# A change to a kernel

A Trainium2 kernel in raw Bass. Each change is traced through the code before it is run; then its result is given, and at the end why.

## The inputs

From the reference program:

~~~python
D_MODEL = 1024
BATCH = 1
SEQ = 4096
DEPTH = 1
CHUNK = 64
D_MIX = D_MODEL
SB_HEADS = 8
SB_HEAD_DIM = 64
SB_WIDTH = SB_HEADS * SB_HEAD_DIM
LRU_WIDTH = D_MIX - SB_WIDTH
LRU_BLOCKS = 8
LRU_BLOCK_W = LRU_WIDTH // LRU_BLOCKS
CONV_W = 4
RG_C = 8.0
Q_BLOCK = 128
N_GROUPS = 4
EXPERTS_PER_GROUP = 8
N_EXPERTS = N_GROUPS * EXPERTS_PER_GROUP
TOP_K_FINE = 2
D_EXPERT = 512
EPS = 1e-6
IN_COLS = 3 * SB_WIDTH + 2 * LRU_WIDTH
kernel_name = "hymba_stickbreak_rglru_hiermoe"
_drawn_inputs = setup_inputs
def setup_inputs(seed: int = 0) -> dict:
    key = jax.random.key(seed)
    ks = jax.random.split(key, 24)
    f32 = jnp.float32
    nrm = lambda k, shp, fan: jax.random.normal(k, shp, f32) * (fan ** -0.5)
    u_dec = jax.random.uniform(ks[10], (LRU_WIDTH,), f32, 0.9, 0.999)
    a0 = u_dec ** (1.0 / RG_C)
    lam = jnp.log(a0) - jnp.log1p(-a0)
    return {
        "x": jax.random.normal(ks[0], (BATCH, SEQ, D_MODEL), f32),
        "norm1_g": 1.0 + 0.05 * jax.random.normal(ks[1], (D_MODEL,), f32),
        "w_in": nrm(ks[2], (D_MODEL, IN_COLS), D_MODEL),
        "conv_w": nrm(ks[3], (CONV_W, LRU_WIDTH), CONV_W),
        "conv_b": 0.02 * jax.random.normal(ks[4], (LRU_WIDTH,), f32),
        "w_rgate": nrm(ks[5], (LRU_BLOCKS, LRU_BLOCK_W, LRU_BLOCK_W), LRU_BLOCK_W),
        "b_rgate": 0.02 * jax.random.normal(ks[6], (LRU_WIDTH,), f32),
        "w_igate": nrm(ks[7], (LRU_BLOCKS, LRU_BLOCK_W, LRU_BLOCK_W), LRU_BLOCK_W),
        "b_igate": 0.02 * jax.random.normal(ks[8], (LRU_WIDTH,), f32),
        "lam": lam,
        "sb_norm_g": 1.0 + 0.05 * jax.random.normal(ks[9], (SB_WIDTH,), f32),
        "lru_norm_g": 1.0 + 0.05 * jax.random.normal(ks[11], (LRU_WIDTH,), f32),
        "w_out": nrm(ks[12], (D_MIX, D_MODEL), D_MIX),
        "norm2_g": 1.0 + 0.05 * jax.random.normal(ks[13], (D_MODEL,), f32),
        "w_group": nrm(ks[14], (D_MODEL, N_GROUPS), D_MODEL),
        "b_group": 0.01 * jax.random.normal(ks[15], (N_GROUPS,), f32),
        "w_fine": nrm(ks[16], (D_MODEL, N_EXPERTS), D_MODEL),
        "b_fine": 0.01 * jax.random.normal(ks[17], (N_EXPERTS,), f32),
        "w_e_gate": nrm(ks[18], (N_EXPERTS, D_MODEL, D_EXPERT), D_MODEL),
        "w_e_up": nrm(ks[19], (N_EXPERTS, D_MODEL, D_EXPERT), D_MODEL),
        "w_e_down": nrm(ks[20], (N_EXPERTS, D_EXPERT, D_MODEL), D_EXPERT),
        "final_g": 1.0 + 0.05 * jax.random.normal(ks[21], (D_MODEL,), f32),
    }
def setup_inputs(seed=0):
    import zlib
    import numpy as np
    out = dict(_drawn_inputs(seed))
    spreads = {}
    factors = {'b_rgate': 6.326, 'b_igate': 5.089, 'b_group': 58.7, 'b_fine': 5.428}
    for name, (base, spread) in spreads.items():
        noise = np.random.default_rng([zlib.crc32(name.encode()), seed]).standard_normal(out[name].shape)
        drawn = base * np.exp(spread * noise) if base else spread * noise
        out[name] = __import__('jax').numpy.asarray(drawn.astype(out[name].dtype))
    for name, factor in factors.items():
        out[name] = (out[name] * factor).astype(out[name].dtype)
    return out
~~~

## The kernel

This version passes the check below. Parts that the changes do not touch are left out, as marked.

~~~python
from contextlib import ExitStack
import numpy as np
import concourse.bass as bass
from concourse import mybir
F32 = mybir.dt.float32
F32R = mybir.dt.float32r
BF16 = mybir.dt.bfloat16
I32 = mybir.dt.int32
U32 = mybir.dt.uint32
ALU = mybir.AluOpType
ACT = mybir.ActivationFunctionType
AX = mybir.AxisListType
P = 128
D = 1024
S = 4096
DC = D // P
GT = 512
NG = S // GT
TT = GT // P
NT = S // P
HD = 64
W_SB = 512
W_LRU = 512
NP = W_SB // P
MIX_TOP = 229344
# ... lines 26 to 32 left out
DE = 512
FC = DE // P
# ... lines 35 to 40 left out
PIECES = 4
MASKED = -1e30
VALID, LATER = S, 2 * S
ROW = 512
def alloc(nc, ctx):
# ... lines 46 to 54 left out
    sb = lambda name, shape, dt=F32, align=32: ctx.enter_context(nc.sbuf_tensor(name, shape, dt, align_bytes=align))
    ps = lambda name, shape, dt=F32: ctx.enter_context(nc.psum_tensor(name, shape, dt))
    return sb, ps, sem
def hold(engine, k, semaphore, value):
    engine.wait_ge(semaphore, value)
    engine.sem_inc(k.passed, 1)
def f32(ap):
    return ap.bitcast(F32)
class Constants:
    def __init__(self, nc, k, io, sem):
        self.nc, self.k, self.io = nc, k, io
# ... lines 66 to 80 left out
    def load_gain(self, sp):
        with self.nc.allow_non_contiguous_dma(reason="4 KB, once"):
            sp.dma_start(self.k.g_norm1[:], self.io.norm1_g.rearrange("(c p) -> p c", p=P)).then_inc(self.gain_loaded, 16)
    def load_others(self, sp):
        k, io = self.k, self.io
        with self.nc.allow_non_contiguous_dma(reason="parameters of a few KB, once"):
            col = lambda v: v.rearrange("(c p) -> p c", p=P)
            for dst, src in ((k.g_mix[:, 0:NP], io.sb_norm_g), (k.g_mix[:, NP:2 * NP], io.lru_norm_g),
# ... lines 89 to 93 left out
class NormedGroups:
    def __init__(self, nc, k, io, sb, ps, sem, tag):
        self.nc, self.k, self.io = nc, k, io
        self.x = sb(tag + "x", [P, TT, D])
        self.junk = sb(tag + "junk", [P, D])
        self.sumsq = sb(tag + "sumsq", [P, TT])
        self.rinv = sb(tag + "rinv", [P, TT])
        self.rms = sb(tag + "rms", [P, TT])
        self.hi = sb(tag + "u_hi", [P, DC, GT], F32R, ROW)
        self.lo = sb(tag + "u_lo", [P, DC, GT], F32R, ROW)
        self.tr = [ps(f"{tag}tr{i}", [P, GT]) for i in range(2)]
        self.x_loaded = [sem(f"{tag}x_loaded{t}") for t in range(TT)]
        self.squared = sem(tag + "squared")
        self.rms_ready = sem(tag + "rms_ready")
        self.rinv_ready = sem(tag + "rinv_ready")
        self.x_scaled = sem(tag + "x_scaled")
        self.transposed = sem(tag + "transposed")
        self.hi_ready = sem(tag + "hi_ready")
        self.lo_ready = sem(tag + "lo_ready")
# ... lines 113 to 115 left out
    def load_after(self, sp, G):
        hold(sp, self.k, self.transposed, G * DC + DC)
        self.load(sp, G + 1)
    def norm(self, act, G):
# ... lines 120 to 127 left out
        nc.scalar.activation(self.rms[:], self.sumsq[:], ACT.Sqrt, scale=1.0 / D,
                             bias=self.k.eps[:]).then_inc(self.rms_ready, 1)
    def scale(self, dve, G):
        dve.wait_ge(self.rms_ready, G + 1)
        self.nc.vector.reciprocal(self.rinv[:], self.rms[:]).then_inc(self.rinv_ready, 1)
        dve.wait_ge(self.rinv_ready, G + 1)
        for t in range(TT):
# ... lines 135 to 149 stand in the diff
            act.wait_ge(self.transposed, G * DC + c + 1)
            nc.scalar.activation(self.hi[:, c, :], self.tr[c % 2][:], ACT.Copy,
                                 scale=self.k.g_norm1[:, c:c + 1]).then_inc(self.hi_ready, 1)
    def low(self, dve, G, chunks=range(DC)):
        nc = self.nc
        for c in chunks:
            dve.wait_ge(self.hi_ready, G * DC + c + 1)
            nc.vector.scalar_tensor_tensor(self.lo[:, c, :], self.tr[c % 2][:], self.k.g_norm1[:, c:c + 1],
                                           f32(self.hi[:, c, :]), ALU.mult, ALU.subtract).then_inc(self.lo_ready, 1)
    def product(self, pe, G, bank, weights, col, chunks):
        nc = self.nc
        for c in chunks:
            pe.wait_ge(self.lo_ready, G * DC + c + 3)
            for n, (w, u) in enumerate(((weights.hi, self.hi), (weights.hi, self.lo), (weights.lo, self.hi))):
                last = nc.tensor.matmul(bank[:], w[:, c, col:col + P], u[:, c, :],
# ... lines 165 to 172 stand in the diff
            for bank, col in zip(banks, cols):
# ... lines 174 to 181 stand in the diff
        self.arrived = [sem(f"{tag}w_arrived{i}") for i in range(depth)]
    def load(self, sp, c):
        i = c % self.depth
        sp.dma_start(self.raw[:, i, :], self.src[c * P:(c + 1) * P, :]).then_inc(self.arrived[i], 16)
class SplitWeights:
    def __init__(self, nc, src, cols, sb, sem, tag, gain=None, ahead=None):
        self.nc, self.gain = nc, gain
        self.hi = sb(tag + "w_hi", [P, DC, cols], F32R, ROW)
        self.lo = sb(tag + "w_lo", [P, DC, cols], F32R, ROW)
        self.source = ahead or RawWeights(nc, src, cols, sb(tag + "w_raw", [P, 2, cols]), sem, tag)
        self.raw, self.arrived, self.depth = self.source.raw, self.source.arrived, self.source.depth
        self.high_ready = sem(tag + "w_high_ready")
        self.low_ready = sem(tag + "w_low_ready")
    def load(self, sp, chunks=range(DC)):
        for c in chunks:
            if c >= self.depth:
                sp.wait_ge(self.low_ready, c - self.depth + 1)
            self.source.load(sp, c)
    def factor(self, c):
        return 1.0 if self.gain is None else self.gain[:, c:c + 1]
    def high(self, act, chunks=range(DC)):
        for c in chunks:
            act.wait_ge(self.arrived[c % self.depth], 16 * (c // self.depth + 1))
            self.nc.scalar.activation(self.hi[:, c, :], self.raw[:, c % self.depth, :], ACT.Copy,
                                      scale=self.factor(c)).then_inc(self.high_ready, 1)
    def low(self, dve, chunks=range(DC)):
        for c in chunks:
            dve.wait_ge(self.high_ready, c + 1)
            self.nc.vector.scalar_tensor_tensor(self.lo[:, c, :], self.raw[:, c % self.depth, :], self.factor(c),
                                                f32(self.hi[:, c, :]), ALU.mult, ALU.subtract).then_inc(self.low_ready, 1)
def first_high(act, weights, ug):
    for c in range(DC):
        weights.high(act, [c])
        ug.high(act, 0, [c])
def first_low(dve, weights, ug):
    for c in range(DC):
        weights.low(dve, [c])
        ug.low(dve, 0, [c])
class StoredGroups:
    def __init__(self, nc, io, hi, lo, early, banks, sem):
        self.nc, self.io, self.hi, self.lo, self.early, self.banks = nc, io, hi, lo, early, banks
        self.early_loaded, self.sixth_loaded = sem("v_early_loaded"), sem("v_sixth_loaded")
        self.odd_loaded, self.tail_loaded = sem("v_odd_loaded"), sem("v_tail_loaded")
        self.sixth = None
    def load(self, sp, G, first, last, dst_hi, dst_lo, loaded):
        for dst, src in ((dst_hi, self.io.u_hi), (dst_lo, self.io.u_lo)):
            rows = src[first * P:last * P, G * GT:(G + 1) * GT].rearrange("(c p) s -> p c s", p=P)
            sp.dma_start(f32(dst), rows).then_inc(loaded, 16)
# ... lines 230 to 233 left out
    def load_odd(self, sp, G):
        self.load(sp, G, 0, 6, self.hi[:, 0:6, :], self.lo[:, 0:6, :], self.odd_loaded)
    def load_tail(self, sp, G):
        self.load(sp, G, 6, DC, self.hi[:, 6:DC, :], self.lo[:, 6:DC, :], self.tail_loaded)
    def chunk(self, odd, c):
        if odd or c >= 6:
            return self.hi[:, c, :], self.lo[:, c, :]
# ... lines 241 to 250 left out
    def product(self, pe, odd, bank, weights, col, chunks, first=0, last=DC - 1):
        for c in chunks:
            hi, lo = self.chunk(odd, c)
            for n, (w, u) in enumerate(((weights.hi, hi), (weights.hi, lo), (weights.lo, hi))):
                end = self.nc.tensor.matmul(bank[:], w[:, c, col:col + P], u,
                                            start=(c == first and n == 0), stop=(c == last and n == 2))
        return end
    def leading_products(self, pe, i, odd, banks, weights, cols, done):
        for c in range(DC):
            self.arrive(pe, i, odd, c)
            pe.wait_ge(weights.low_ready, c + 1)
            for bank, col in zip(banks, cols):
                end = self.product(pe, odd, bank, weights, col, [c])
                if c == DC - 1:
                    end.then_inc(done, 1)
def qkv(nc, k, io, ug, const, next_weights, groups):
    with ExitStack() as outer:
        sb, ps, sem = alloc(nc, outer)
        weights = SplitWeights(nc, io.w_in[:, 0:3 * W_SB], 3 * W_SB, sb, sem, "qkv_")
# ... lines 270 to 276 stand in the diff
            dv = sb("qkv_dv", [P, NP, GT])
            st_dv = [sb(f"qkv_st_dv{i}", [P, GT]) for i in range(2)]
# ... lines 279 to 282 left out
            dv_ready = sem("qkv_dv_ready")
            v_carried = sem("qkv_v_carried")
            dv_transposed = sem("qkv_dv_transposed")
            dv_staged = sem("qkv_dv_staged")
            dv_stored = [sem(f"qkv_dv_stored{i}") for i in range(2)]
            qk_done = sem("qkv_qk_done")
            qk_high = sem("qkv_qk_high")
            qk_low = sem("qkv_qk_low")
# ... lines 291 to 302 stand in the diff
                for j in range(lead, NP):
                    pe.wait_ge(qk_low, G * 8 + j + 1)
                    ug.product(pe, G, out[j], weights, 2 * W_SB + j * P, range(DC)).then_inc(v_done, 1)
# ... lines 306 to 313 stand in the diff
                        ug.product(pe, G, out[j], weights, W_SB + j * P, range(DC)).then_inc(qk_done, 1)
                    else:
                        ug.product(pe, G, out[j], weights, W_SB + j * P, range(DC // 2))
                        if not last:
# ... lines 318 to 324 stand in the diff
                ug.first_transposes(pe, 0)
                pe_group(pe, 0, False, NP)
# ... lines 327 to 329 left out
            def split_high(act, G, m):
                act.wait_ge(qk_done, G * 8 + m + 1)
                act.wait_ge(qk_stored[m % 4], G * 64 + (m // 4) * 32 + 32)
                nc.scalar.activation(st_hi[m % 4][:], out[m % 4][:], ACT.Copy).then_inc(qk_high, 1)
# ... lines 334 to 340 stand in the diff
                for j in range(NP):
                    act.wait_ge(v_done, G * NP + j + 1)
                    act.wait_ge(v_carried, G * NP + j + 1)
                    nc.scalar.activation(v[:, j, 1:GT + 1], out[j][:], ACT.Copy).then_inc(v_copied, 1)
                    if j == 1 and not last:
# ... lines 346 to 353 stand in the diff
                split_high(act, G, 7)
            @block.scalar
            def _(act):
                act.wait_ge(const.filled, 1)
                ug.norm(act, 0)
                act.wait_ge(const.gain_loaded, 16)
                first_high(act, weights, ug)
# ... lines 361 to 364 left out
            def split_low(dve, G, m):
                dve.wait_ge(qk_high, G * 8 + m + 1)
                nc.vector.tensor_tensor(st_lo[m % 4][:], out[m % 4][:], f32(st_hi[m % 4][:]),
                                        ALU.subtract).then_inc(qk_low, 1)
            def dve_group(dve, G, first, last):
                if not first:
                    ug.low(dve, G, range(2, DC))
                for j in range(NP):
                    dve.wait_ge(v_copied, G * NP + j + 1)
                    dve.wait_ge(dv_transposed, G * NP + j + 1)
                    nc.vector.tensor_tensor(dv[:, j, :], v[:, j, 0:GT], v[:, j, 1:GT + 1],
                                            ALU.subtract).then_inc(dv_ready, 1)
                    nc.vector.tensor_copy(k.v_last[:, bass.ds(G * TT + j * NT, TT)], v[:, j, P::P])
                    dve.wait_ge(dv_ready, G * NP + j + 1)
# ... lines 379 to 387 left out
            def _(dve):
                nc.vector.memset(v[:], 0.0).then_inc(v_zeroed, 1)
                dve.wait_ge(v_zeroed, 1)
                dve.sem_inc(v_carried, NP)
                dve.sem_inc(ug.lo_ready, 2)
                dve.sem_inc(qk_low, 4)
                dve.sem_inc(dv_transposed, NP)
                dve.sem_inc(dv_staged, 2)
# ... lines 396 to 402 left out
                nc.vector.tensor_copy(k.ident_r[:], k.ident[:]).then_inc(const.filled, 1)
                dve.wait_ge(const.filled, 2)
            def store_qk(sp, G, m):
                dst_hi, dst_lo = (io.q_hi, io.q_lo) if m < 4 else (io.k_hi, io.k_lo)
                hold(sp, k, qk_low, G * 8 + m + 5)
                rows = slice((m % 4) * P, (m % 4 + 1) * P)
                sp.dma_start(dst_hi[rows, bass.ds(G * GT, GT)], f32(st_hi[m % 4][:])).then_inc(qk_stored[m % 4], 16)
                sp.dma_start(dst_lo[rows, bass.ds(G * GT, GT)], f32(st_lo[m % 4][:])).then_inc(qk_stored[m % 4], 16)
            def store_dv(sp, G, j):
                hold(sp, k, dv_staged, G * NP + j + 3)
                dst = io.dv[bass.ds(G * GT, GT), j * P:(j + 1) * P].rearrange("(b p) c -> p b c", p=P)
                sp.dma_start(dst, st_dv[j % 2][:].rearrange("p (b c) -> p b c", b=TT)).then_inc(dv_stored[j % 2], 16)
# ... lines 415 to 417 left out
            def store_rows(sp, G):
                hold(sp, k, ug.lo_ready, G * DC + DC + 2)
                for dst, src in ((io.u_hi, ug.hi), (io.u_lo, ug.lo)):
                    rows = dst[:, bass.ds(G * GT, GT)].rearrange("(c p) s -> p c s", p=P)
                    sp.dma_start(rows, f32(src[:])).then_inc(u_stored, 16)
            def sp_group(sp, G, last):
# ... lines 424 to 426 left out
                if last:
                    sp.wait_ge(ug.transposed, NG * DC)
# ... lines 429 to 434 left out
            def _(sp):
# ... lines 436 to 439 left out
                ug.load(sp, 0)
# ... lines 441 to 452 left out
                for s in dv_stored:
                    sp.wait_ge(s, 16 * (2 * NG + 1))
def lru(nc, k, io, ahead, groups):
    with ExitStack() as outer:
        sb, ps, sem = alloc(nc, outer)
        weights = SplitWeights(nc, io.w_in[:, 3 * W_SB:], 2 * W_LRU, sb, sem, "lru_", ahead=ahead)
        groups.sixth = sb("lru_sixth", [P, 2, GT], F32R, ROW)
        gates = sb("lru_gates", [P, 2, NL, HD])
        slope = sb("lru_slope", [P, NL])
        neg_slope = sb("lru_neg_slope", [P, NL])
        with ExitStack() as ctx:
            sb, ps, sem = alloc(nc, ctx)
# ... lines 465 to 467 left out
            out = [ps(f"lru_out{i}", [P, GT]) for i in range(4)]
            gate_out = [[ps(f"lru_gate_out{i}", [P, GT]) for i in range(2)], groups.banks]
# ... lines 470 to 504 left out
            def half_of(half):
                return slice(half * HD, (half + 1) * HD)
# ... lines 507 to 512 left out
            def _(sp):
# ... lines 514 to 519 left out
                for n, src in enumerate((io.w_rgate, io.w_igate)):
                    for half in range(2):
                        lanes = slice(64 * half, 64 * half + 64)
# ... lines 523 to 545 left out
            def pe_gates(pe, G, j):
# ... lines 547 to 551 left out
                for n in range(2):
                    for half in range(2):
                        lanes, there = half_of(half), half_of(half ^ n)
# ... lines 555 to 744 left out
    rows = {0: NG - 1, NG - 1: 0}.get(G, G) if isinstance(G, int) else G
# ... lines 746 to 753 left out
    scale = HD ** -0.5
    with ExitStack() as ctx:
        sb, ps, sem = alloc(nc, ctx)
        k_hi, k_lo, q_hi, q_lo = (([main[:, g * GT:(g + 1) * GT] for g in range(NG - 1)] + [k.chunk[:, i, :]])
                                  for i, main in enumerate(sb("att_" + n, [P, S - GT], F32R, ROW) for n in ("k_hi", "k_lo", "q_hi", "q_lo")))
        dv = sb("att_dv", [P, NT, P])
# ... lines 760 to 1003 left out
def mix(nc, k, io, raw_weights):
    with ExitStack() as outer:
        sb, ps, sem = alloc(nc, outer)
        weights = SplitWeights(nc, io.w_out, D, sb, sem, "mix_", gain=k.g_mix, ahead=raw_weights)
        with ExitStack() as ctx:
            sb, ps, sem = alloc(nc, ctx)
            RING = 4
# ... lines 1011 to 1035 left out
            tr = [ps(f"mix_tr{i}", [P, GT]) for i in range(2)]
# ... lines 1037 to 1040 left out
            hi_ready = sem("mix_hi_ready")
            sq_ready = sem("mix_sq_ready")
            lo_ready = sem("mix_lo_ready")
# ... lines 1044 to 1055 left out
            u2_ready = sem("mix_u2_ready")
            u2_transposed = sem("mix_u2_transposed")
            u2_t_ready = sem("mix_u2_t_ready")
# ... lines 1059 to 1102 left out
            def select(dve, G):
# ... lines 1104 to 1124 left out
                for c in range(TOPK):
# ... lines 1126 to 1129 left out
                    link(V.scalar_tensor_tensor(s_eq[:], s_eq[:], -2.0 * NE, along(NE), ALU.mult, ALU.add))
                    link(V.tensor_reduce(first, s_eq[:], AX.X, ALU.min))
                    link(V.tensor_tensor(found[:], s_eq[:], spread(first, NE), ALU.is_equal))
                    if c == 0:
                        link(V.scalar_tensor_tensor(s_fine[:], s_hot[:], 3 * MASKED, s_fine[:], ALU.mult, ALU.add))
                link(V.tensor_tensor(k.both[:, bass.ds(G * TT * NE, TT * NE)].rearrange("p (t e) -> p t e", e=NE),
                                     s_hot[:], s_eq[:], ALU.add))
                link(V.tensor_tensor(k.dist[:, bass.ds(G * TT, TT)], s_top[1][:], s_top[0][:], ALU.subtract))
# ... lines 1138 to 1147 left out
                    nc.gpsimd.tensor_tensor(sq4[:, t % 2, :, :], halves[:, :, 0, :], halves[:, :, 1, :], ALU.add).then_inc(sq4_ready, 1)
            @block.gpsimd
            def _(pool):
# ... lines 1151 to 1161 stand in the diff
                pe.wait_ge(logits_ready, T + 1)
                for c in range(DC):
                    last = nc.tensor.matmul(logits[:], u2_t[:, t % 2, c, :], w_router[:, c, :],
                                            start=(c == 0), stop=(c == DC - 1))
                last.then_inc(logits_done, 1)
            def pe_sums(pe, T, t):
                pe.wait_ge(sq4_ready, T + 1)
                pe.wait_ge(rms_ready, T + 1)
                for half in range(2):
                    end = nc.tensor.matmul(sums[:, half:half + 1], sq4[:, t % 2, half, :], k.ones[:], start=True, stop=True)
                end.then_inc(sums_done, 1)
            def pe_first_tile(pe):
                pe.wait_ge(lo_ready, 1)
                for half in range(2):
                    for n in range(2):
                        pe.wait_ge((half_ready, h_ready)[half], n + 1)
                    for c in range(half * NP, half * NP + NP):
                        pe.wait_ge(weights.low_ready, c + 1)
                        for n in range(2):
                            for m, (a, w) in enumerate(((hi, weights.hi), (lo, weights.hi), (hi, weights.lo))):
                                end = nc.tensor.matmul(half_out[half][n][:], a[:, 0, c, :], w[:, c, n * GT:(n + 1) * GT],
                                                       start=(c == half * NP and m == 0),
                                                       stop=(c == half * NP + NP - 1 and m == 2))
                            if c == half * NP + NP - 1:
                                end.then_inc((first_done, second_done)[half], 1)
                    if half == 0:
                        pe_sums(pe, 0, 0)
            def pe_group(pe, G, first, last):
                for t in range(RING):
# ... lines 1191 to 1195 left out
                    pe.wait_ge(lo_ready, T + 1)
                    for half in range(2):
                        for n in range(2):
                            pe.wait_ge((half_ready, h_ready)[half], T * 2 + n + 1)
                            for c in range(half * NP, half * NP + NP):
                                for m, (a, w) in enumerate(((hi, weights.hi), (lo, weights.hi), (hi, weights.lo))):
                                    end = nc.tensor.matmul(half_out[half][n][:], a[:, t, c, :],
# ... lines 1203 to 1205 left out
                            end.then_inc((first_done, second_done)[half], 1)
# ... lines 1207 to 1219 left out
            def act_hi(act, G, t):
# ... lines 1221 to 1223 left out
                nc.scalar.activation(hi[:, t, :, :], raw[t], ACT.Copy).then_inc(hi_ready, 1)
# ... lines 1225 to 1227 left out
                nc.scalar.activation(sq[:, t % 2, :, :], raw[t], ACT.Square).then_inc(sq_ready, 1)
            def act_u2_t(act, T, t):
# ... lines 1230 to 1236 stand in the diff
                    T = G * RING + t
                    act.wait_ge(sums_done, T + 3)
                    act.wait_ge(rinv_ready, T + 1)
                    nc.scalar.activation(rms[:], sums[:], ACT.Sqrt, scale=1.0 / W_SB, bias=k.eps[:]).then_inc(rms_ready, 1)
# ... lines 1241 to 1249 left out
                    nc.scalar.activation(u2[:, t, :], h[:, t, :], ACT.Square, accum_out=sum2[:]).then_inc(squared, 1)
                    act.wait_ge(squared, T + 2)
                    act.wait_ge(rinv2_ready, T + 1)
                    nc.scalar.activation(rms2[:], sum2[:], ACT.Sqrt, scale=1.0 / D, bias=k.eps[:]).then_inc(rms2_ready, 1)
            @block.scalar
            def _(act):
                act_hi(act, 0, 0)
                weights.high(act, range(2))
# ... lines 1258 to 1262 left out
            def dve_low(dve, G, t):
                T = G * RING + t
                dve.wait_ge(hi_ready, T + 1)
                nc.vector.tensor_tensor(lo[:, t, :, :], raw[t], f32(hi[:, t, :, :]), ALU.subtract).then_inc(lo_ready, 1)
# ... lines 1267 to 1269 left out
            def dve_group(dve, G, first, last):
                for t in range(RING):
# ... lines 1272 to 1278 left out
                    for n in range(2):
                        cols = slice(n * GT, (n + 1) * GT)
                        dve.wait_ge(first_done, T * 2 + n + 1)
                        nc.vector.scalar_tensor_tensor(h[:, t, cols], half_out[0][n][:], rinv[:, 0:1], x[:, t, cols],
                                                       ALU.mult, ALU.add).then_inc(half_ready, 1)
# ... lines 1284 to 1287 left out
                    for n in range(2):
# ... lines 1289 to 1291 left out
                        nc.vector.scalar_tensor_tensor(h[:, t, cols], half_out[1][n][:], rinv[:, 1:2], h[:, t, cols],
                                                       ALU.mult, ALU.add).then_inc(h_ready, 1)
# ... lines 1294 to 1319 left out
class ExpertWeights:
# ... lines 1321 to 1323 left out
        self.chunks = [DC, DC, FC]
        self.raw = sb("ew_raw", [P, MATRICES, WM])
        self.hi = sb("ew_hi", [P, MATRICES, WM], F32R, ROW)
        self.lo = sb("ew_lo", [P, MATRICES, WM], F32R, ROW)
# ... lines 1328 to 1338 left out
    def high(self, act, m, e):
        act.wait_ge(self.loaded[m], e * 16 + 16)
        for i in range(PIECES):
            cols = slice(i * WM // PIECES, (i + 1) * WM // PIECES)
            self.nc.scalar.activation(self.hi[:, m, cols], self.raw[:, m, cols], ACT.Copy).then_inc(self.high_ready[m], 1)
    def low(self, engine, m, e, pieces=range(PIECES)):
        for i in pieces:
            cols = slice(i * WM // PIECES, (i + 1) * WM // PIECES)
            engine.wait_ge(self.high_ready[m], e * PIECES + i + 1)
            engine.tensor_tensor(self.lo[:, m, cols], self.raw[:, m, cols], f32(self.hi[:, m, cols]),
                                 ALU.subtract).then_inc(self.low_ready[m], 1)
    def passes(self, a_hi, a_lo, m, chunks, col):
        row = WM // self.chunks[m]
# ... lines 1352 to 1356 left out
        sb, ps, sem = alloc(nc, ctx)
# ... lines 1358 to 1367 left out
        sums = sb("rt_sums", [P, 2, NE * NT])
# ... lines 1369 to 1392 left out
        weights = k.weights
# ... lines 1394 to 1522 left out
def experts(nc, k, io):
    with ExitStack() as ctx:
        sb, ps, sem = alloc(nc, ctx)
        weights = k.weights
# ... lines 1527 to 1530 left out
        xg = sb("ex_xg", [P, D])
        x_hi, x_lo = sb("ex_x_hi", [P, DC, P], F32R, ROW), sb("ex_x_lo", [P, DC, P], F32R, ROW)
        silu = sb("ex_silu", [P, DE])
        hidden = sb("ex_hidden", [P, DE])
        h_hi, h_lo = sb("ex_h_hi", [P, FC, P], F32R, ROW), sb("ex_h_lo", [P, FC, P], F32R, ROW)
        y = sb("ex_y", [P, D])
        gate, up = ps("ex_gate", [P, DE]), ps("ex_up", [P, DE])
        h_tr = [ps(f"ex_h_tr{i}", [P, GT])[:, 0:2 * P] for i in range(2)]
        x_tr = [ps(f"ex_x_tr{i}", [P, GT]) for i in range(2)]
# ... lines 1540 to 1542 left out
        gathered = k.x_gathered
        x_transposed = [sem(f"ex_x_transposed{i}") for i in range(2)]
        x_hi_ready = [sem(f"ex_x_hi_ready{i}") for i in range(2)]
        x_lo_ready = [sem(f"ex_x_lo_ready{i}") for i in range(2)]
        gate_done, up_done = sem("ex_gate_done"), sem("ex_up_done")
        silu_ready = sem("ex_silu_ready")
        hidden_ready = sem("ex_hidden_ready")
        h_transposed = [sem(f"ex_h_transposed{i}") for i in range(2)]
        h_hi_ready = [sem(f"ex_h_hi_ready{i}") for i in range(2)]
        h_lo_ready = sem("ex_h_lo_ready")
# ... lines 1553 to 1571 left out
        def _(pool):
            def x_index(T):
                nc.gpsimd.tensor_copy(index["x"][:], k.ids[:, 0, bass.ds(T, 1)]).then_inc(index_ready, 1)
            def gather_x():
                pool.indirect_dma_start(out=xg[:], out_offset=None, in_=io.u2,
                                        in_offset=bass.IndirectOffsetOnAxis(ap=index["x"][:], axis=0)).then_inc(gathered, 16)
# ... lines 1578 to 1599 left out
                nc.gpsimd.tensor_copy(index["first"][:], k.ids[:, 1, bass.ds(T, 1)]).then_inc(first_index_ready, 1)
# ... lines 1601 to 1630 left out
            free_out(T + 1)
            scatter_first(T + 1)
            scatter_later(T + 1)
# ... lines 1634 to 1649 stand in the diff
            last.then_inc(gate_done, 1)
        def up_product(pe, e):
            pe.wait_ge(weights.high_ready[1], e * PIECES + PIECES)
            for n, (a, x, w) in enumerate(weights.passes(x_hi, x_lo, 1, range(DC), 0)):
                if n == 2 * DC:
                    pe.wait_ge(weights.low_ready[1], e * PIECES + PIECES)
# ... lines 1656 to 1674 stand in the diff
                        pe.wait_ge(weights.low_ready[2], e * PIECES + PIECES)
                    last = nc.tensor.matmul(down[n][:], h, w, start=(i == 0), stop=(i == 3 * FC - 1))
                last.then_inc(down_done[n], 1)
        @block.tensor
        def _(pe):
            pe.wait_ge(gathered, 16)
# ... lines 1681 to 1684 left out
            pe.wait_ge(gathered, 32)
            transpose_x(pe)
            n = tiles(pe)
            with pe.Fori(1, n) as T:
                e = expert(pe, T)
                pe.wait_ge(silu_ready, T)
# ... lines 1691 to 1697 stand in the diff
            transpose_hidden(pe, n)
            down_product(pe, n, expert(pe, n - 1))
# ... lines 1700 to 1724 stand in the diff
        def square_results(act, T):
            for half in range(2):
# ... lines 1727 to 1732 left out
            nc.scalar.activation(rms[:], total[:], ACT.Sqrt, scale=1.0 / D, bias=k.eps[:]).then_inc(rms_ready, 1)
        @block.scalar
        def _(act):
            x_high(act, 0)
            e, last = expert(act, 0), last_tile(act, 0)
            with act.If_eq(last, 1):
                act.wait_ge(gate_done, 1)
                weights.high(act, 0, e + 1)
# ... lines 1741 to 1743 left out
            with act.If_eq(last, 1):
                weights.high(act, 1, e + 1)
            def act_tile(T, finish):
# ... lines 1747 to 1756 left out
                act.wait_ge(hidden_ready, T)
# ... lines 1758 to 1770 left out
        def multiply(dve, T):
            dve.wait_ge(silu_ready, T + 1)
            dve.wait_ge(up_done, T + 1)
            nc.vector.tensor_tensor(hidden[:], silu[:], up[:], ALU.mult).then_inc(hidden_ready, 1)
        def add_results(dve, T):
            dve.wait_ge(h_gathered, T * 16)
            dve.wait_ge(out_ready, T + 1)
            for n in range(2):
                cols = slice(n * GT, (n + 1) * GT)
                dve.wait_ge(down_done[n], T + 1)
                nc.vector.scalar_tensor_tensor(y[:, cols], down[n][:], k.slot_weight[:, bass.ds(T - 1, 1)], acc[:, cols],
                                               ALU.mult, ALU.add).then_inc(y_ready[n], 1)
# ... lines 1783 to 1835 left out
def routed_experts(nc, k, io):
    with ExitStack() as ctx:
        sb, ps, sem = alloc(nc, ctx)
        k.weights = ExpertWeights(nc, k, io, sb, sem)
# ... lines 1840 to 1845 left out
    io.q_hi, io.q_lo = scratch("q_hi", [W_SB, S]), scratch("q_lo", [W_SB, S])
    io.k_hi, io.k_lo = scratch("k_hi", [W_SB, S]), scratch("k_lo", [W_SB, S])
    io.dv = scratch("dv", [S, W_SB])
    io.u_hi, io.u_lo = scratch("u_hi", [D, S]), scratch("u_lo", [D, S])
    io.mix_t = scratch("mix_t", [D, S])
    io.h = scratch("h", [S, D])
    io.u2 = scratch("u2", [S, D])
    with ExitStack() as ctx:
        sb, ps, sem = alloc(nc, ctx)
# ... lines 1855 to 1860 left out
        k.ident, k.ident_r = sb("ident", [P, P]), sb("ident_r", [P, P], F32R)
        k.rest, k.ones_bf, k.ones = sb("rest", [P, P], BF16), sb("ones_bf", [P, P], BF16), sb("ones", [P, 1])
        k.g_norm1, k.g_mix = sb("g_norm1", [P, DC]), sb("g_mix", [P, DC])
# ... lines 1864 to 1869 left out
        ahead = nc.alloc_sbuf_tensor_at("mix_raw_a", [P, 2, DC, P], F32, offset=MIX_TOP - 2 * D * 4)
# ... lines 1871 to 1882 left out
                lru_raw = RawWeights(nc, io.w_in[:, 3 * W_SB:], 2 * W_LRU, raw, sem_front, "lru_")
# ... lines 1884 to 1891 left out
        k.first = sb("first", [P, TOPK, NT])
        k.both = sb("both", [P, NT * NE], BF16)
# ... lines 1894 to 1906 left out
    io, arrays = Names(), {}
# ... lines 1908 to 1914 left out
        io.__dict__[name] = ap
    io.out = nc.dram_tensor("out", (batch * S, D), F32, kind="ExternalOutput").ap()
# ... lines 1917 to 1919 left out
~~~

## The check

Each version is built for the chip and then run in the instruction-level simulator with its race detector on. The run must end, and the outputs must be finite and agree with the reference within bounds. A version can fail by a data race, a semaphore race, a deadlock, NaN or inf, wrong values, a read of memory that it has not written, or a refusal by the build. The simulator fills memory that was never written with NaN and refuses most reads of bytes that still belong to an earlier tile.

## Change 1, to the kernel above

~~~diff
--- before.py
+++ after.py
@@ -135,15 +135,22 @@
             dve.wait_ge(self.x_loaded[t], G * 16 + 16)
             self.nc.vector.tensor_scalar(self.x[:, t, :], self.x[:, t, :], self.rinv[:, t:t + 1], None,
                                          ALU.mult).then_inc(self.x_scaled, 1)
-    def transpose(self, pe, G, c):
-        nc = self.nc
+    def transpose_half(self, c, t, half):
+        lanes = slice(half * HD, (half + 1) * HD)
+        return self.nc.tensor.transpose(self.tr[c % 2][:, t * P + half * HD:t * P + (half + 1) * HD],
+                                        self.x[lanes, t, c * P:(c + 1) * P], self.k.ident[lanes, lanes])
+    def transpose_pair(self, pe, G, c):
         if c == 0:
-            pe.wait_ge(self.x_scaled, G * TT + TT)
-        pe.wait_ge(self.lo_ready, G * DC + c + 1)
+            hold(pe, self.k, self.x_scaled, G * TT + TT)
+        hold(pe, self.k, self.lo_ready, G * DC + c + 2)
         for t in range(TT):
-            last = nc.tensor.transpose(self.tr[c % 2][:, t * P:(t + 1) * P], self.x[:, t, c * P:(c + 1) * P],
-                                       self.k.ident[:])
-        last.then_inc(self.transposed, 1)
+            self.transpose_half(c, t, 0)
+            self.transpose_half(c + 1, t, 1)
+        for t in range(TT):
+            first = self.transpose_half(c, t, 1)
+            second = self.transpose_half(c + 1, t, 0)
+        first.then_inc(self.transposed, 1)
+        second.then_inc(self.transposed, 1)
     def high(self, act, G, chunks=range(DC)):
         nc = self.nc
         for c in chunks:
@@ -165,8 +172,7 @@
                                         start=(c == 0 and n == 0), stop=(c == DC - 1 and n == 2))
         return last
     def first_transposes(self, pe, G):
-        self.transpose(pe, G, 0)
-        self.transpose(pe, G, 1)
+        self.transpose_pair(pe, G, 0)
     def leading_products(self, pe, G, banks, weights, cols, done):
         for c in range(DC):
             pe.wait_ge(weights.low_ready, c + 1)
@@ -174,8 +180,8 @@
                 last = self.product(pe, G, bank, weights, col, [c])
                 if c == DC - 1:
                     last.then_inc(done, 1)
-            if c + 2 < DC:
-                self.transpose(pe, G, c + 2)
+            if c % 2 == 0 and c + 2 < DC:
+                self.transpose_pair(pe, G, c + 2)
 class RawWeights:
     def __init__(self, nc, src, cols, raw, sem, tag, depth=2):
         self.nc, self.src, self.raw, self.depth = nc, src, raw, depth
@@ -270,7 +276,7 @@
         with ExitStack() as ctx:
             sb, ps, sem = alloc(nc, ctx)
             out = [ps(f"qkv_out{i}", [P, GT]) for i in range(4)]
-            dv_tr = [ps(f"qkv_dv_tr{i}", [P, GT]) for i in range(2)]
+            dv_tr = ps("qkv_dv_tr", [P, 2, 2, TT, HD])
             st_hi = [sb(f"qkv_st_hi{i}", [P, GT], F32R) for i in range(4)]
             st_lo = [sb(f"qkv_st_lo{i}", [P, GT], F32R) for i in range(4)]
             v = sb("qkv_v", [P, NP, GT + 1])
@@ -291,12 +297,15 @@
             qk_stored = [sem(f"qkv_qk_stored{i}") for i in range(4)]
             block = ctx.enter_context(nc.Block())
             def pe_dv(pe, G, j):
-                pe.wait_ge(dv_ready, G * NP + j + 1)
-                pe.wait_ge(dv_staged, G * NP + j + 1)
-                for b in range(TT):
-                    last = nc.tensor.transpose(dv_tr[j % 2][:, b * P:(b + 1) * P],
-                                               dv[:, j, b * P:(b + 1) * P], k.ident[:])
-                last.then_inc(dv_transposed, 1)
+                hold(pe, k, dv_ready, G * NP + j + 2)
+                hold(pe, k, dv_staged, G * NP + j + 2)
+                for jj in (j, j + 1):
+                    for b in range(TT):
+                        for half in range(2):
+                            lanes = slice(half * HD, (half + 1) * HD)
+                            last = nc.tensor.transpose(dv_tr[:, half, jj % 2, b, :],
+                                                       dv[lanes, jj, b * P:(b + 1) * P], k.ident[lanes, lanes])
+                last.then_inc(dv_transposed, 2)
             def pe_group(pe, G, last, lead=LEAD):
                 pe.wait_ge(qk_low, G * 8 + lead)
                 ug.leading_products(pe, G, out[:lead], weights, [2 * W_SB + j * P for j in range(lead)], v_done)
@@ -306,8 +315,8 @@
                 for j in range(NP):
                     pe.wait_ge(v_copied, G * NP + j + 1)
                     ug.product(pe, G, out[j], weights, j * P, range(DC)).then_inc(qk_done, 1)
-                    if j > 0:
-                        pe_dv(pe, G, j - 1)
+                    if j == 2:
+                        pe_dv(pe, G, 0)
                 for j in range(NP):
                     pe.wait_ge(qk_low, G * 8 + j + 5)
                     if j < NP - 1:
@@ -318,7 +327,7 @@
                             ug.first_transposes(pe, G + 1)
                         ug.product(pe, G, out[j], weights, W_SB + j * P, range(DC // 2, DC)).then_inc(qk_done, 1)
                     if j == 0:
-                        pe_dv(pe, G, NP - 1)
+                        pe_dv(pe, G, 2)
             @block.tensor
             def _(pe):
                 pe.wait_ge(const.selected, 1)
@@ -334,7 +343,9 @@
             def stage_dv(act, G, j):
                 act.wait_ge(dv_transposed, G * NP + j + NP + 1)
                 act.wait_ge(dv_stored[j % 2], G * 32 + (j // 2) * 16 + 16)
-                nc.scalar.activation(st_dv[j % 2][:], dv_tr[j % 2][:], ACT.Copy).then_inc(dv_staged, 1)
+                nc.scalar.activation(st_dv[j % 2][:].rearrange("p (b half d) -> p b half d", half=2, d=HD),
+                                     dv_tr[:, :, j % 2, :, :].rearrange("p half b d -> p b half d"),
+                                     ACT.Copy).then_inc(dv_staged, 1)
             def act_group(act, G, first, last):
                 if not first:
                     ug.high(act, G, range(2, DC))
@@ -346,8 +357,9 @@
                         ug.norm(act, G + 1)
                 for m in range(7):
                     split_high(act, G, m)
-                    if 0 < m <= NP:
-                        stage_dv(act, G, m - 1)
+                    if m in (3, 5):
+                        stage_dv(act, G, m - 3)
+                        stage_dv(act, G, m - 2)
                 if not last:
                     act.wait_ge(u_stored, G * 32 + 32)
                     ug.high(act, G + 1, range(2))
@@ -1151,11 +1163,13 @@
                 nc.gpsimd.iota(iota_i[:], pattern=[[1, P]], base=0, channel_multiplier=0).then_inc(iota_made, 1)
                 groups(pool, pool_group)
             def pe_transposes(pe, T, t):
-                pe.wait_ge(u2_ready, T + 2)
-                pe.wait_ge(u2_t_ready, T + 1)
+                hold(pe, k, u2_ready, T + 2)
+                hold(pe, k, u2_t_ready, T + 1)
                 for c in range(DC):
-                    last = nc.tensor.transpose(tr[c // 4][:, (c % 4) * P:(c % 4 + 1) * P], u2[:, t, c * P:(c + 1) * P],
-                                               k.ident[:])
+                    for half in range(2):
+                        lanes = slice(half * HD, (half + 1) * HD)
+                        last = nc.tensor.transpose(tr[half][:, c * HD:(c + 1) * HD], u2[lanes, t, c * P:(c + 1) * P],
+                                                   k.ident[lanes, lanes])
                 last.then_inc(u2_transposed, 1)
             def pe_logits(pe, T, t):
                 pe.wait_ge(u2_t_ready, T + 2)
@@ -1230,7 +1244,8 @@
                 act.wait_ge(u2_transposed, T + 1)
                 act.wait_ge(logits_done, T + 1)
                 for i in range(2):
-                    end = nc.scalar.activation(u2_t[:, t % 2, 4 * i:4 * i + 4, :], tr[i][:].rearrange("p (c n) -> p c n", c=4), ACT.Copy)
+                    end = nc.scalar.activation(u2_t[:, t % 2, :, i * HD:(i + 1) * HD],
+                                               tr[i][:].rearrange("p (c n) -> p c n", c=DC), ACT.Copy)
                 end.then_inc(u2_t_ready, 1)
             def act_group(act, G, first, last):
                 for t in range(RING):
@@ -1634,16 +1649,19 @@
             hold(pool, k, h_scattered, T * 16 + 32)
             hold(pool, k, out_scattered, T * 16 + 32)
         def transpose_x(pe):
-            for half in range(2):
-                for c in range(4):
-                    last = nc.tensor.transpose(x_tr[half][:, c * P:(c + 1) * P],
-                                               xg[:, (4 * half + c) * P:(4 * half + c + 1) * P], k.ident[:])
-                last.then_inc(x_transposed[half], 1)
+            for c in range(DC):
+                for half in range(2):
+                    lanes = slice(half * HD, (half + 1) * HD)
+                    last = nc.tensor.transpose(x_tr[half][:, c * HD:(c + 1) * HD], xg[lanes, c * P:(c + 1) * P],
+                                               k.ident[lanes, lanes])
+                    if c == DC - 1:
+                        last.then_inc(x_transposed[half], 1)
         def gate_product(pe, T, e):
             pe.wait_ge(weights.high_ready[0], e * PIECES + PIECES)
             for n, (a, x, w) in enumerate(weights.passes(x_hi, x_lo, 0, range(DC), 0)):
-                if n % 4 == 0 and n < 2 * DC:
-                    pe.wait_ge((x_lo_ready if a is x_lo else x_hi_ready)[n // 4 % 2], T + 1)
+                if n in (0, DC):
+                    for half in range(2):
+                        pe.wait_ge((x_lo_ready if a is x_lo else x_hi_ready)[half], T + 1)
                 if n == 2 * DC:
                     pe.wait_ge(weights.low_ready[0], e * PIECES + PIECES)
                 last = nc.tensor.matmul(gate[:], x, w, start=(n == 0), stop=(n == 3 * DC - 1))
@@ -1656,19 +1674,22 @@
                 last = nc.tensor.matmul(up[:], x, w, start=(n == 0), stop=(n == 3 * DC - 1))
             last.then_inc(up_done, 1)
         def transpose_hidden(pe, T):
-            pe.wait_ge(hidden_ready, T)
-            for half in range(2):
-                for f in range(2 * half, 2 * half + 2):
-                    last = nc.tensor.transpose(h_tr[half][:, (f % 2) * P:(f % 2 + 1) * P], hidden[:, f * P:(f + 1) * P],
-                                               k.ident[:])
-                last.then_inc(h_transposed[half], 1)
+            hold(pe, k, hidden_ready, T)
+            for f in range(FC):
+                for half in range(2):
+                    lanes = slice(half * HD, (half + 1) * HD)
+                    last = nc.tensor.transpose(h_tr[half][:, f * HD:(f + 1) * HD], hidden[lanes, f * P:(f + 1) * P],
+                                               k.ident[lanes, lanes])
+                    if f == FC - 1:
+                        last.then_inc(h_transposed[half], 1)
         def down_product(pe, T, e):
             pe.wait_ge(weights.high_ready[2], e * PIECES + PIECES)
             for n in range(2):
                 pe.wait_ge(y_ready[n], T)
                 for i, (a, h, w) in enumerate(weights.passes(h_hi, h_lo, 2, range(FC), n * GT)):
-                    if n == 0 and i in (0, 2):
-                        pe.wait_ge(h_hi_ready[i // 2], T)
+                    if n == 0 and i == 0:
+                        for half in range(2):
+                            pe.wait_ge(h_hi_ready[half], T)
                     if n == 0 and i == FC:
                         pe.wait_ge(h_lo_ready, T * 2)
                     if n == 0 and i == 2 * FC:
@@ -1691,7 +1712,7 @@
                 gate_product(pe, T, e)
                 transpose_hidden(pe, T)
                 up_product(pe, e)
-                pe.wait_ge(gathered, T * 16 + 32)
+                hold(pe, k, gathered, T * 16 + 32)
                 transpose_x(pe)
                 down_product(pe, T, expert(pe, T - 1))
             n = tiles(pe)
@@ -1700,25 +1721,26 @@
         def x_high(act, T):
             for half in range(2):
                 act.wait_ge(x_transposed[half], T + 1)
-                nc.scalar.activation(x_hi[:, 4 * half:4 * half + 4, :], x_tr[half][:].rearrange("p (c n) -> p c n", c=4),
+                nc.scalar.activation(x_hi[:, :, half * HD:(half + 1) * HD], x_tr[half][:].rearrange("p (c n) -> p c n", c=DC),
                                      ACT.Copy).then_inc(x_hi_ready[half], 1)
         def x_low(dve, T):
             for half in range(2):
-                chunks = slice(4 * half, 4 * half + 4)
+                rows = slice(half * HD, (half + 1) * HD)
                 dve.wait_ge(x_hi_ready[half], T + 1)
-                nc.vector.tensor_tensor(x_lo[:, chunks, :], x_tr[half][:].rearrange("p (c n) -> p c n", c=4),
-                                        f32(x_hi[:, chunks, :]), ALU.subtract).then_inc(x_lo_ready[half], 1)
+                nc.vector.tensor_tensor(x_lo[:, :, rows], x_tr[half][:].rearrange("p (c n) -> p c n", c=DC),
+                                        f32(x_hi[:, :, rows]), ALU.subtract).then_inc(x_lo_ready[half], 1)
         def hidden_high(act, T):
             act.wait_ge(down_done[1], T)
             for half in range(2):
                 act.wait_ge(h_transposed[half], T)
-                nc.scalar.activation(h_hi[:, 2 * half:2 * half + 2, :], h_tr[half].rearrange("p (f n) -> p f n", f=2),
+                nc.scalar.activation(h_hi[:, :, half * HD:(half + 1) * HD], h_tr[half].rearrange("p (f n) -> p f n", f=FC),
                                      ACT.Copy).then_inc(h_hi_ready[half], 1)
         def hidden_low(dve, T):
             for half in range(2):
                 dve.wait_ge(h_hi_ready[half], T)
-                nc.vector.tensor_tensor(h_lo[:, 2 * half:2 * half + 2, :], h_tr[half].rearrange("p (f n) -> p f n", f=2),
-                                        f32(h_hi[:, 2 * half:2 * half + 2, :]), ALU.subtract).then_inc(h_lo_ready, 1)
+                rows = slice(half * HD, (half + 1) * HD)
+                nc.vector.tensor_tensor(h_lo[:, :, rows], h_tr[half].rearrange("p (f n) -> p f n", f=FC),
+                                        f32(h_hi[:, :, rows]), ALU.subtract).then_inc(h_lo_ready, 1)
         def activate(act, T):
             act.wait_ge(gate_done, T + 1)
             nc.scalar.activation(silu[:], gate[:], ACT.Silu).then_inc(silu_ready, 1)
~~~

### Trace

1. The hunks in order.
- `transpose` becomes `transpose_half` and `transpose_pair`: 64-lane transposes of `x` into `tr[0]`, `tr[1]`; waits on `x_scaled`, `lo_ready` through `hold`; two increments of `transposed`.
- `first_transposes` issues pair (0,1).
- `leading_products` issues pair (c+2, c+3) after each even c.
- `dv_tr` becomes one PSUM tensor `[P, 2, 2, TT, HD]`.
- `pe_dv` handles j and j+1, waits `dv_ready`, `dv_staged` at +2, increments `dv_transposed` by 2; called at q-loop j=2 and k-loop j=0.
- `stage_dv` reads a strided view; called in pairs at m=3 and m=5.
- mix: `pe_transposes` and `act_u2_t` use one bank per token half.
- experts: `transpose_x`, `transpose_hidden`, the high and low splits and the product waits go by token half; `hidden_ready`, `gathered` become holds.

2. Operands. The input `x[lanes, t, c*P:(c+1)*P]` is 64×128, the identity block `ident[lanes, lanes]` is 64×64, the output is 128 partitions × 64 fp32 columns. Both SBUF operands start at partition 0 or both at 64, as the Trainium skill, "TensorE: Matmul & The Clock Gate", requires of a row tile. Column `t*P + half*HD + i` holds token `t*128 + half*64 + i`, the old layout.

3. Row tiles. The Trainium skill, "PSUM — Partial Sum Buffer", states that different row tiles may not access one bank at the same time and that software must synchronise them. Half 0 and half 1 are different row tiles. Banks per site:
- `dv_tr[:, half, ...]`: one half is 2·4·64·4 = 2048 bytes, so each half has a bank's worth to itself.
- mix `tr[half]`, `x_tr[half]`: 8·64 = 512 columns, one row tile per bank.
- `h_tr[half]`: 4·64 = 256 columns, one row tile per bank.
- `transpose_pair`, c=0: the first loop writes `tr[0]` with half 0 and `tr[1]` with half 1; the second writes `tr[0]` with half 1 and `tr[1]` with half 0.

4. Do two row tiles meet in one bank in `transpose_pair`? The sequence at the seam is: (tr0, half 0, t=3), (tr1, half 1, t=3), (tr0, half 1, t=0), (tr1, half 0, t=0). No wait stands between the loops. The write (tr1, half 1) is followed in `tr[1]` by (tr1, half 0) with one instruction between. That instruction, (tr0, half 1), shares its row tile with the first of the two, so it may serialise them on the array, but no semaphore does. This is a possible bank conflict on the first pair; the Trainium skill does not say that an intervening instruction suffices.

5. `lo_ready` starts at 2 (`dve.sem_inc(ug.lo_ready, 2)`), so low of chunk k in group G brings it to G·8+k+3. The pair (c, c+1) overwrites banks last read by low(c−2) and low(c−1). The second gives G·8+c+2, which is the hold. For G=0, c=0 it is 2, met by the initial increment; for c=6 it is G·8+8, low(5). Low waits `hi_ready`, so the ScalarE reads are covered as well. No cycle: low(c−1) needs only the previous pair.

6. `transposed` still gains 8 per group. The increments sit on the last two transposes: `first` gives G·8+c+1, `second` gives G·8+c+2. `high` for chunk c waits G·8+c+1 and reads `tr[c%2]` while `second` may still write the other bank. All writes to `tr[c%2]` precede `first`, and matmuls complete in program order, so the read is ordered. `load_after` still sees G·8+8.

7. Writes of `dv_tr`, group 0. `dv_staged` starts at 2, `dv_transposed` at 4. `pe_dv(0,0)` holds `dv_ready` ≥ 2 and `dv_staged` ≥ 2, then raises `dv_transposed` to 6. `pe_dv(0,2)` holds `dv_ready` ≥ 4 and `dv_staged` ≥ 4, which means stage 0 and stage 1 are complete, then gives 8. `pe_dv(1,0)` holds `dv_staged` ≥ 6, all four stages of group 0. For G=7, j=2 the hold is 32 = 2+28+2. TensorE never writes either bank while a stage reads it.

8. Reads of `dv_tr`. `stage_dv` waits G·4+j+5: 5, 6, 7, 8 for G=0. The values 5 and 7 are passed by a single increment of 2 from one matmul, so one increment meets each wait. The source view has dims half (step 512 elements), b (64), d (1); it reads both banks, and `(b half d)` rebuilds the channel order. The VectorE overwrite waits `dv_transposed` ≥ G·4+j+1; for G=1 these are 5..8, met by the transposes that read group 0's `dv[:, j]`.

9. Can the new order deadlock? TensorE: q0, q1, q2, `pe_dv(0)`, q3, k0, `pe_dv(2)`, k1. ScalarE: `split_high` 0..3, stage 0, stage 1, 4, 5, stage 2, stage 3. `pe_dv(2)` needs stages 0 and 1, which follow `split_high(3)`, needing q3, already issued. `split_high(5)` needs k1, behind `pe_dv(2)`, which is by then released. Stage 2 waits `dv_stored[0]` ≥ G·32+32, that is `store_dv(0)`, which holds `dv_staged` ≥ G·4+3. The order of stores in `sp_group` and the rest of `dve_group` are left out. Stage 0 now comes later than before (after m=3 rather than m=1), and `split_high(4)` waits `qk_stored[0]`; the printed lines show no cycle.

10. mix. `act_u2_t` copies `tr[i]` as (c=8, n=64) into `u2_t[:, t%2, :, i*64:(i+1)*64]`; the two copies fill the slot. `u2_transposed` fires on the last transpose, and `u2_t_ready` on the second copy still guards the rewrite of `tr` at unchanged values.

11. experts. Every chunk of `x_hi` now needs both halves; `gate_product` waits on both at n=0 and, for `x_lo`, at n=8. The order inside `passes` is left out; the old waits at n = 0, 4, 8, 12 chose by the same `a is x_lo` test. `down_product` waits on both `h_hi_ready` at i=0 and `h_lo_ready` ≥ 2T at i=4. `x_transposed[0]` fires at c=7, half 0, when only a `x_tr[1]` write remains. The rewrite of `x_tr` follows a `gate_product` that waited for both lows. The rewrite of `x_hi[:, :, rows]` follows `x_transposed`, which comes after `up_product` on TensorE. The holds add increments of `k.passed`, on which no printed line waits.

12. Weighing. Counts, layouts and waits close at steps 5 to 11. The one open place is the seam in `transpose_pair`, where each of `tr[0]` and `tr[1]` changes row tile with no semaphore, only one instruction of another bank between. Every other site gives each row tile a bank of its own; this one does not, and it runs in the first pair of the kernel. The forecast is a PSUM bank conflict between row tiles, reported as a data race; a pass is the alternative if the intervening transpose counts as ordering.

Verdict before the run: it fails with a data race (chance of passing: 42 in 100).

### Result

The version failed with a data race.

~~~text
PsumBankConflict: PSUM bank conflict (core 0): PE WRITE(u_tr0) and the earlier PE WRITE(u_tr0) both use PSUM bank 0, partitions 0-31, and nothing orders them: the earlier instruction is PE instruction #7 and engine PE is only synchronized with PE instructions through #0. PSUM collision: two Tensor Engine matmuls from different row tiles (stationary operands at SBUF partitions 0 and 64, tiling mode 64x128) write the same PSUM bank quadrant (partitions 0-127 and 0-127) without ordering. The PE array runs different row tiles of one tiling mode concurrently; on trn2 this is NRT error 1004 (PSUM_COLLISION) at 4 or more fp32 columns per matmul and silently wrong sums at 1-2 columns.
Prior Instruction I-67 :  PE Matmult out=[dt.float32@u_tr0_set+384:[[512, 128], [1, 64]]] in=[dt.float32@ident_set:[[128, 64], [1, 64]], dt.float32@u_x_set+3072:[[4096, 64], [1, 128]]] start_tensor_calc=True stop_tensor_calc=True is_transpose=True tile_size=(64, 128) tile_position=(0, 0) 
Current Instruction I-69 :  PE Matmult out=[dt.float32@u_tr0_set+64:[[512, 128], [1, 64]]] in=[dt.float32@ident_set+8256:[[128, 64], [1, 64]], dt.float32@u_x_set+262144:[[4096, 64], [1, 128]]] start_tensor_calc=True stop_tensor_calc=True is_transpose=True tile_size=(64, 128) tile_position=(64, 0) 
~~~

## Trying a fix

Step 4 found it: I-67 writes `u_tr0+384` (half 0, t=3) and I-69 writes `u_tr0+64` (half 1, t=0), at tile positions (0, 0) and (64, 0). The repair must supply a completion wait at that seam, for both banks and every pair.

~~~diff
--- before.py
+++ after.py
@@ -109,4 +109,5 @@
         self.x_scaled = sem(tag + "x_scaled")
         self.transposed = sem(tag + "transposed")
+        self.crossed = sem(tag + "crossed")
         self.hi_ready = sem(tag + "hi_ready")
         self.lo_ready = sem(tag + "lo_ready")
@@ -146,5 +147,7 @@
         for t in range(TT):
             self.transpose_half(c, t, 0)
-            self.transpose_half(c + 1, t, 1)
+            last = self.transpose_half(c + 1, t, 1)
+        last.then_inc(self.crossed, 1)
+        hold(pe, self.k, self.crossed, G * (DC // 2) + c // 2 + 1)
         for t in range(TT):
             first = self.transpose_half(c, t, 1)
~~~

The last transpose of the first loop raises `crossed`, and TensorE holds for it before either bank changes row tile. Four pairs per group give G·4 + c//2 + 1. Between pairs, `lo_ready` already orders the banks through `transposed` and `hi_ready`. The remaining risks are one more semaphore and a fault the early stop hid, such as the left-out store order around `stage_dv`. The other sites keep one row tile per bank, so a pass is likely. Chance of passing: 83 in 100.

The patched version passed the check.

The run confirms that the wait on `crossed` orders the row-tile change, and that the check finds no second fault; the patched version was not run on a chip. It cures the fault. It also holds back the whole second loop of each pair until the first has completed. The sentence before the patch, that the repair "must supply a completion wait", is too strong: one bank for each row tile, as step 3 finds at the other sites, would also do.

## Why change 1 failed

The rule is stated both by the message and by the Trainium skill, "PSUM — Partial Sum Buffer": TensorE writes from different row tiles of one tiling mode into one bank quadrant need software ordering. Before the change each transpose took all 128 lanes, so the writes of a bank shared one tile position and queue order was enough. A chip is exposed too: these writes are wider than the message's limit for the error.

The trace in hindsight. Steps 3 and 4 decided it, and they hold: they set the row-tile rule against each site and listed the seam. Step 4 followed the `tr[1]` pair, while the message names the `tr[0]` pair, one instruction earlier; step 12 covers both banks.

Step 4 guessed that the transpose in between "may serialise them", where it shares its row tile with the first write of the `tr[1]` pair. In the `tr[0]` pair of the message, the transpose in between shares its row tile with the second write and writes another bank, and the simulator does not count it as ordering. The run stopped there, so it reports nothing on the `tr[1]` pair.

Step 3 assumed that `dv_tr` starts on a bank boundary. Steps 9 and 11 rested on left-out lines (`sp_group`, `dve_group`, `passes`). The patched version leaves those sites as the change made them, and it passed, so the simulator found no conflict, deadlock or wrong value there.

To carry over. Where matmuls or transposes run in row tiles, list for each PSUM bank, in issue order, the SBUF start partition of the operands (the row tile) of every write. Any change of row tile within a bank quadrant, between writes of one tiling mode, needs an explicit drain between the two writes or a semaphore wait, direct or through other engines, that puts the second write after the completion of the first. Disjoint columns or a write to another bank in between do not replace it.
